# A change to a kernel

A Trainium2 kernel in Tile for eight cores. Each change is traced through the code before it is run; then its result is given, and at the end why.

## The inputs

From the reference program:

~~~python
D_MODEL = 1024
BATCH = 1
SEQ = 1024
DEPTH = 1
MIX_WIDTH = D_MODEL
RET_HEADS = 4
RET_DK = MIX_WIDTH // (2 * RET_HEADS)
RET_DV = MIX_WIDTH // (2 * RET_HEADS)
RET_WIDTH = RET_HEADS * RET_DV
RET_CHUNK = 128
DIFF_HEADS = 4
DIFF_DQK = MIX_WIDTH // (4 * DIFF_HEADS)
DIFF_DV = 2 * DIFF_DQK
DIFF_WIDTH = DIFF_HEADS * DIFF_DV
Q_BLOCK = 128
IN_SPLITS = [RET_HEADS * RET_DK, RET_HEADS * RET_DK, RET_WIDTH, RET_WIDTH,
             DIFF_HEADS * 2 * DIFF_DQK, DIFF_HEADS * 2 * DIFF_DQK, DIFF_WIDTH]
IN_COLS = sum(IN_SPLITS)
IN_OFFSETS = [int(o) for o in np.cumsum(IN_SPLITS)[:-1]]
PEER_HEADS = 8
PEER_TOPK = 16
N_KEYS = 128
N_EXPERTS = N_KEYS * N_KEYS
PEER_DQ = 256
PEER_TOKEN_BLOCK = 128
RMS_EPS = 1e-6
NEG_INF = -1e30
kernel_name = "hybrid_retnet_diffattn_peer"
_drawn_inputs = setup_float32
def setup_float32(seed: int = 0) -> dict:
    key = jax.random.key(0)
    ks = jax.random.split(key, 13)
    f = jnp.float32
    x = jax.random.normal(ks[0], (BATCH, SEQ, D_MODEL), f)
    norm_mix_g = 1.0 + 0.02 * jax.random.normal(ks[1], (DEPTH, D_MODEL), f)
    w_in = jax.random.normal(ks[2], (DEPTH, D_MODEL, IN_COLS), f) * D_MODEL ** -0.5
    diff_lambda = 0.1 * jax.random.normal(ks[3], (DEPTH, 4, DIFF_DQK), f)
    diff_subln_g = 1.0 + 0.02 * jax.random.normal(ks[4], (DEPTH, DIFF_DV), f)
    w_out = jax.random.normal(ks[5], (DEPTH, MIX_WIDTH, D_MODEL), f) * MIX_WIDTH ** -0.5
    norm_ffn_g = 1.0 + 0.02 * jax.random.normal(ks[6], (DEPTH, D_MODEL), f)
    peer_wq = jax.random.normal(ks[7], (DEPTH, D_MODEL, PEER_HEADS * PEER_DQ), f) * D_MODEL ** -0.5
    peer_subkeys = jax.random.normal(ks[8], (DEPTH, PEER_HEADS, 2, N_KEYS, PEER_DQ // 2), f) * (PEER_DQ // 2) ** -0.5
    peer_u = jax.random.normal(ks[9], (DEPTH, N_EXPERTS, D_MODEL), f) * D_MODEL ** -0.5
    peer_v = jax.random.normal(ks[10], (DEPTH, N_EXPERTS, D_MODEL), f) * PEER_TOPK ** -0.5
    final_norm_g = 1.0 + 0.02 * jax.random.normal(ks[11], (D_MODEL,), f)
    return {"x": x, "norm_mix_g": norm_mix_g, "w_in": w_in, "diff_lambda": diff_lambda,
            "diff_subln_g": diff_subln_g, "w_out": w_out, "norm_ffn_g": norm_ffn_g,
            "peer_wq": peer_wq, "peer_subkeys": peer_subkeys, "peer_u": peer_u,
            "peer_v": peer_v, "final_norm_g": final_norm_g}
def setup_float32(seed=0):
    import zlib
    import numpy as np
    out = dict(_drawn_inputs(seed))
    spreads = {}
    factors = {'diff_lambda': 7.069, 'diff_subln_g': 4.006, 'norm_ffn_g': 9.808, 'final_norm_g': 8.041}
    for name, (base, spread) in spreads.items():
        noise = np.random.default_rng([zlib.crc32(name.encode()), seed]).standard_normal(out[name].shape)
        drawn = base * np.exp(spread * noise) if base else spread * noise
        out[name] = __import__('jax').numpy.asarray(drawn.astype(out[name].dtype))
    for name, factor in factors.items():
        out[name] = (out[name] * factor).astype(out[name].dtype)
    return out
def setup_inputs():
    return {k: jnp.asarray(v).astype(jnp.bfloat16) for k, v in setup_float32(0).items()}
~~~

## The kernel

This version passes the check below. Parts that the changes do not touch are left out, as marked.

~~~python
from contextlib import ExitStack
import numpy as np
import ml_dtypes
import concourse.bass as bass
import concourse.tile as tile
from concourse import mybir
from concourse.replica_groups import get_hbm_peer
F32 = mybir.dt.float32
F16 = mybir.dt.float16
BF = mybir.dt.bfloat16
U16 = mybir.dt.uint16
OP = mybir.AluOpType
AF = mybir.ActivationFunctionType
AX = mybir.AxisListType
GROUPS = [list(range(8))]
SEG = [16 // (a + 1) for a in range(16)]
START = np.cumsum([0] + SEG)[:16]
NCAND = sum(SEG)
BIGNEG = -3.0e38
def input_shard_spec():
    return {}
def _tables():
# ... lines 23 to 44 left out
    dec = np.concatenate([startx.reshape(-1), dstartx.reshape(-1), iota16.reshape(-1)])
    return dict(
        dmask=dmask.astype(np.float16),
        causal=np.stack([causal, causT], 2).astype(ml_dtypes.bfloat16),
# ... lines 49 to 52 left out
        rep8=(np.arange(8)[:, None] == m[None, :] % 8).astype(ml_dtypes.bfloat16),
        ones=np.ones((128, 128), np.float16),
        idf=np.eye(128).astype(np.float16),
        idb=np.eye(128).astype(ml_dtypes.bfloat16),
        iotax=np.broadcast_to(np.arange(128)[None, :, None], (128, 128, 16)).astype(np.float16),
        dec=np.broadcast_to(dec[None], (128, dec.size)).astype(np.float16),
    )
def kernel(tc, ins, outs):
# ... lines 61 to 64 left out
    ET = mybir.EngineType
# ... lines 66 to 68 left out
    V, S, G, T = nc.vector, nc.scalar, nc.gpsimd, nc.tensor
    K = 1024
    def xchg(dst, src, stream, rearrange=None, repeat=None):
        with tc.collective(replica_groups=GROUPS, shared_outs=[dst], sems=1, stream=stream) as cc:
            (recv,) = cc.sems
            inc = cc.remote_dma_broadcast_einops(dst, src, remote_sem=recv, rearrange=rearrange, repeat=repeat)
            cc.wait_inc(recv, inc, acquire=[dst])
    with ExitStack() as es:
# ... lines 77 to 81 left out
        def bt(shape, dt, off, name):
            return big.tile(shape, dt, offset=int(off), name=name)
        def pa(shape, dt, name):
            return pools[0].tile(shape, dt, name=name, tag="a")
        def pb(shape, dt, name):
            return pools[1].tile(shape, dt, name=name, tag="b")
        idf = cst.tile([128, 128], F16, name="idf")
        idb = cst.tile([128, 128], BF, name="idb")
        gmix = cst.tile([128, 8], BF, name="gmix")
        gffn = cst.tile([128, 8], BF, name="gffn")
        xt = [bt([128, 2, 1024], BF, (96 + 4 * q) * K, f"x{q}") for q in range(2)]
        xv = x[0].rearrange("(i e two r) d -> e two r i d", e=2, two=2, r=64)
        def load_x(hf):
            for e in range(2):
                nc.sync.dma_start(
                    out=xt[hf][64 * e:64 * e + 64, :, :],
                    in_=xv[e, bass.ds(spar, 1), :, 2 * hf:2 * hf + 2, :].rearrange("o r i d -> (o r) i d"))
# ... lines 99 to 104 left out
        def load_w(s):
            return nc.sync.dma_start(out=wdst[s], in_=wv[s, :, :, bass.ds(shead, 1), :].rearrange("p k o c -> p k (o c)"))
        nc.scalar.dma_start(out=idb[:], in_=tab["idb"][:, :])
        nc.scalar.dma_start(out=gmix[:], in_=ins["norm_mix_g"][0].rearrange("(k p) -> p k", p=128), allow_slow_non_contiguous=True)
        wrm = cst.tile([128, 1], F32, name="wrm")
        G.memset(wrm[:], 0.0)
        epsT = cst.tile([128, 2], F32, name="epsT")
        G.memset(epsT[:, 0:1], 1e-6)
        G.memset(epsT[:, 1:2], 4e-6)
        def table(func, src=None):
            S.activation(out=wrm[:], in_=wrm[:] if src is None else src, func=func, scale=0.0, bias=epsT[:, 0:1])
        def rstd(dst, src, scale, bias):
            S.activation(out=dst, in_=src, func=AF.Sqrt, scale=scale, bias=bias)
            V.reciprocal(out=dst, in_=dst)
        table(AF.Sqrt)
        ones = cst.tile([128, 128], F16, name="ones")
        load_x(0)
        load_x(1)
        load_w(5)
        nc.sync.dma_start(out=idf[:], in_=tab["idf"][:, :])
        load_w(1)
        nc.sync.dma_start(out=ones[:], in_=tab["ones"][:, :])
        load_w(4)
        load_w(0)
# ... lines 129 to 156 left out
        dl = cst.tile([128, 4, 64], BF, name="dl")
        gsub = cst.tile([128, 1], BF, name="gsub")
        def load_misc():
            first = nc.sync.dma_start(out=dl[:], in_=ins["diff_lambda"][0:1, :, :].to_broadcast([128, 4, 64]))
            nc.sync.dma_start(out=gsub[:], in_=ins["diff_subln_g"][0].rearrange("(p o) -> p o", o=1), allow_slow_non_contiguous=True)
            nc.sync.dma_start(out=gffn[:], in_=ins["norm_ffn_g"][0].rearrange("(k p) -> p k", p=128), allow_slow_non_contiguous=True)
            nc.sync.dma_start(out=dmask[:], in_=tab["dmask"][bass.ds(spid, 1), :, :, :, :].rearrange("o p u d m -> (o p) u d m"))
            return first
        gmf = cst.tile([128, 8], F32, name="gmf")
        V.tensor_copy(out=gmf[:], in_=gmix[:])
        ss4 = cst.tile([128, 4], F32, name="ss4")
        rs4 = cst.tile([128, 4], F32, name="rs4")
        rs4h = cst.tile([128, 4], F32, name="rs4h")
# ... lines 170 to 172 left out
        V.memset(wz[:], 0.0)
        def warm(n, l=None, r=None, pool=None):
            ps = (pool or pa)([128, 512], F32, "warm")
            for _ in range(n):
                T.matmul(ps[:], l if l is not None else wz[:, 0:128], r if r is not None else wz[:], start=True, stop=True)
        def rewarm(n, pool=None):
            warm(n, ones[:], dmask[:, 0, :, :].rearrange("p d m -> p (d m)"), pool)
        def xpose(hf):
            for z in range(2):
                ps = (pb if hf == 0 else pa)([128, 4, 2, 128], BF, f"pt{hf}{z}")
                for k in range(4):
                    for j in range(2):
# ... lines 185 to 192 left out
        def norm_sq(js):
            for j in js:
                src = xt[j // 2][:, j % 2, :]
                junk = bt([128, 1024], BF, (167 + 2 * (j % 2)) * K, f"junk{j}")
                if j != 2:
                    S.activation(out=junk[:], in_=src, func=AF.Square, accum_out=ss4[:, j:j + 1])
                else:
                    V.scalar_tensor_tensor(out=junk[:], in0=src, scalar=1.0, in1=src, op0=OP.mult, op1=OP.mult, accum_out=ss4[:, j:j + 1])
        def norms():
            rstd(rs4[:], ss4[:], 1.0 / 1024, epsT[:, 0:1])
            table(AF.Exp, ss4[:, 0:1])
            V.tensor_scalar(out=rs4h[:], in0=rs4[:], scalar1=0.5, scalar2=None, op0=OP.mult)
        def norm_rows():
            pr = pa([128, 4, 128], F32, "prB")
            for j in range(4):
                dg = sm.tile([128, 128], F16, name="dg", bufs=4)
                V.tensor_scalar(out=dg[:], in0=idf[:], scalar1=rs4[:, j:j + 1], scalar2=None, op0=OP.mult)
                T.matmul(pr[:, j, :], ones[:], dg[:], start=True, stop=True)
            S.activation(out=rB[:], in_=pr[:].rearrange("p j m -> p (j m)"), func=AF.Copy)
        kr = [bt([128, 512], F16, (135 + u) * K, f"kr{u}") for u in range(2)]
        qr = bt([128, 512], F16, 137 * K, "qr")
        sil = bt([128, 4, 128], F32, 143 * K, "sil")
        def proj_mm(s, kts, ps=None):
            if ps is None:
                ps = pa([128, 512], F32, "pp")
            for kt in kts:
                T.matmul(ps[:], win[s][:, kt, :], xT[:, kt, :], start=kt == 0, stop=kt == 7)
            return ps
        def proj_ev(s, ps):
            if s == 1:
                return V.tensor_tensor(out=kr[0][:], in0=ps[:], in1=rB[:], op=OP.mult)
            elif s == 0:
                V.tensor_tensor(out=qr[:], in0=ps[:], in1=rB[:], op=OP.mult)
            elif s == 5:
                V.tensor_tensor(out=kA[0][0:64, :], in0=ps[0:64, :], in1=rB[0:64, :], op=OP.mult)
                return V.tensor_tensor(out=kB[0][64:128, :], in0=ps[64:128, :], in1=rB[64:128, :], op=OP.mult)
            else:
                V.scalar_tensor_tensor(out=qA[0:64, :], in0=ps[0:64, :], scalar=0.125, in1=rB[0:64, :], op0=OP.mult, op1=OP.mult)
                V.scalar_tensor_tensor(out=qB[64:128, :], in0=ps[64:128, :], scalar=0.125, in1=rB[64:128, :], op0=OP.mult, op1=OP.mult)
        def proj_vg(b):
            ps = pb([128, 384], F32, "pp")
            for kt in range(8):
                T.matmul(ps[:], xT[:, kt, b * 128:(b + 1) * 128], wvg[:, kt, :, :].rearrange("p s c -> p (s c)"), start=kt == 0, stop=kt == 7)
            vlast = S.activation(out=vv[0][:, b, :, 0:128], in_=ps[:, 0:256].rearrange("p (s c) -> p s c", s=2), func=AF.Copy, scale=rs4[:, b:b + 1])
            th = sm.tile([128, 128], F32, name="th", bufs=2)
            rg = sm.tile([128, 128], F32, name="rg", bufs=2)
            S.activation(out=th[:], in_=ps[:, 256:384], func=AF.Tanh, scale=rs4h[:, b:b + 1])
            V.tensor_scalar(out=rg[:], in0=ps[:, 256:384], scalar1=rs4[:, b:b + 1], scalar2=None, op0=OP.mult)
            V.scalar_tensor_tensor(out=sil[:, b, :], in0=th[:], scalar=1.0, in1=rg[:], op0=OP.add, op1=OP.mult)
            return vlast
        ysend = bt([128, 8, 2, 64], F16, 161 * K, "ysend")
        yrecv = bt([128, 2, 8, 64], F16, 163 * K, "yrecv")
        nlam = cst.tile([128, 1], F32, name="nlam")
        gsf = cst.tile([128, 1], F32, name="gsf")
        PT, smk = {}, {}
        halves = ((qA, kA, 96), (qB, kB, 32))
        def blk(i):
            return slice(i * 128, (i + 1) * 128)
        psS = {}
        def att_s(i, z):
            n = i + 1
            q_, k_, row = halves[z]
            ps = psS[i, z] = pa([128, 2, 512], F32, "psS")
            for u in range(2):
                if i:
                    T.matmul(ps[:, u, 0:i * 128], q_[:, blk(i)], k_[u][:, 0:i * 128], start=True, stop=True)
                T.matmul(ps[:, u, blk(i)], q_[:, blk(i)], k_[u][:, blk(i)], start=True, stop=False)
                T.matmul(ps[:, u, blk(i)], idb[:], causal[:, 0, u, :], start=False, stop=True)
            with nc.allow_low_precision("row max rounded to fp16"):
                V.tensor_reduce(out=nmw[z][i][:, row:row + 1], in_=ps[:, :, 0:n * 128], axis=AX.XY, op=OP.max, negate=True)
        def att_p(i, z):
            q_, k_, row = halves[z]
            pn = psS[i, z][:, 0, 0:128]
            T.matmul(pn, nmw[z][i][:], idf[:], start=True, stop=True)
            S.activation(out=q_[row:row + 1, blk(i)], in_=psS[i, z][row:row + 1, 0, 0:128], func=AF.Copy)
        def att_t(i, z):
            n = i + 1
            q_, k_, row = halves[z]
            ps = pa([128, 2, 4, 128], F32, "psT")
            for u in range(2):
                for kb in range(n):
                    T.matmul(ps[:, u, kb, :], k_[u][:, blk(kb)], q_[:, blk(i)], start=True, stop=kb != i)
                    if kb == i:
                        T.matmul(ps[:, u, kb, :], idb[:], causal[:, 1, u, :], start=False, stop=True)
            PT[i, z] = bt([128, 2, 4, 128], F16, (96 + 4 * i + 2 * z) * K, f"PT{i}{z}")
            S.activation(out=PT[i, z][:, :, 0:n, :], in_=ps[:, :, 0:n, :], func=AF.Exp)
        def att_r(i):
            n = i + 1
            smk[i] = bt([128, 2, 4, 128], F16, (145, 147, 167, 169)[i] * K, f"smk{i}")
            for u in range(2):
                ps = pb([128, 4, 128], F32, "pr")
                for kb in range(n):
                    T.matmul(ps[:, kb, :], kr[u][:, blk(kb)], qr[:, blk(i)], start=True, stop=True)
                V.tensor_tensor(out=smk[i][:, u, 0:n, :], in0=ps[:, 0:n, :], in1=dmask[:, u, 3 - i:4, :], op=OP.mult)
        class PoView:
            def __init__(self, r, d):
                self.r, self.d = r, d
            def __getitem__(self, k):
                p, z, c = k
                if isinstance(z, slice):
                    return self.d[p, z.start - 1:z.stop - 1, c]
                return self.d[p, z - 1, c] if z else self.r[p, c]
        pos = {}
        def att_av(i):
            late = i < 2
            if late:
                po = PoView(pb([128, 130], F32, "por"), pa([128, 2, 130], F32, "pod"))
            else:
                po = pb([128, 3, 130], F32, "po")
            kbs = [(u, kb) for u in range(2) for kb in range(i + 1)]
            for z in range(3):
# ... lines 304 to 307 left out
            if late:
                pos[i] = po
                return
            pos[i] = bt([128, 3, 130], F32, (112 + 2 * i) * K, f"pos{i}")
            if i % 2:
# ... lines 313 to 316 left out
        yy = [sm.tile([128, 2, 2, 128], F16, name="yy", bufs=2) for _ in range(2)]
        ssr = cst.tile([128, 4], F32, name="ssr")
        ssd = cst.tile([128, 4], F32, name="ssd")
        def jk():
            return sm.tile([128, 128], F16, name="jk", bufs=3)[:]
        def zrec(i):
            rz = sm.tile([128, 2], F32, name="rz", bufs=4)
            V.reciprocal(out=rz[:].unsqueeze(2), in_=pos[i][:, 1:3, 128:129])
            return rz
        def zlam(rz):
            V.tensor_tensor(out=rz[:, 1:2], in0=rz[:, 1:2], in1=nlam[:], op=OP.mult)
        def ret_sq(i):
            S.activation(out=jk(), in_=pos[i][:, 0, 0:128], func=AF.Square, accum_out=ssr[:, i:i + 1])
        def norm_a3():
            ret_sq(3)
            rz = zrec(3)
            zlam(rz)
            dy = pos[3][:, 1, 0:128]
            S.activation(out=dy, in_=dy, func=AF.Copy, scale=rz[:, 0:1])
            V.scalar_tensor_tensor(out=dy, in0=pos[3][:, 2, 0:128], scalar=rz[:, 1:2], in1=dy, op0=OP.mult, op1=OP.add)
        def norm_a2():
            rz = zrec(2)
            zlam(rz)
            dy, d2 = pos[2][:, 1, 0:128], pos[2][:, 2, 0:128]
            G.tensor_scalar(out=dy, in0=dy, scalar1=rz[:, 0:1], scalar2=None, op0=OP.mult)
            G.tensor_scalar(out=d2, in0=d2, scalar1=rz[:, 1:2], scalar2=None, op0=OP.mult)
            G.tensor_tensor(out=dy, in0=dy, in1=d2, op=OP.add)
        def root(t, sc, b):
            S.activation(out=t[:], in_=t[:], func=AF.Sqrt, scale=sc, bias=epsT[:, b:b + 1])
        def norm_0():
# ... lines 347 to 356 left out
            for j in (0, 1):
                V.scalar_tensor_tensor(out=dy[j][:], in0=pos[j][:, 2, 0:128], scalar=rz[j][:, 1:2], in1=dy[j][:], op0=OP.mult, op1=OP.add)
            for j in (0, 1):
                V.scalar_tensor_tensor(out=jk(), in0=dy[j][:], scalar=1.0, in1=dy[j][:], op0=OP.mult, op1=OP.mult, accum_out=ssd[:, j:j + 1])
# ... lines 361 to 375 left out
        def att_yT():
            pt = {(0, 0): pa([128, 2, 2, 128], F16, "pt0")}
            pt[0, 1] = pt[0, 0]
            for k in (1, 0):
                pt[1, k] = pb([128, 2, 128], F16, f"pt1{k}")
            for g, k in ((0, 0), (0, 1), (1, 1), (1, 0)):
                for j in range(2):
                    T.transpose(pt[g, k][:, k, j, :] if g == 0 else pt[g, k][:, j, :], yy[g][:, k, j, :], idf[:])
            def dst(g, k):
                return ysend[:, 4 * g:4 * g + 4, k, :].rearrange("p (j s) m -> p j s m", j=2)
            def src(g, k):
                return (pt[0, 0][:, k] if g == 0 else pt[g, k][:]).rearrange("p j (s m) -> p j s m", s=2)
            for k in range(2):
                V.tensor_scalar(out=dst(0, k), in0=src(0, k), scalar1=gsf[:] if k else 1.0, scalar2=None, op0=OP.mult)
            S.activation(out=dst(1, 1), in_=src(1, 1), func=AF.Copy, scale=gsf[:])
            return V.tensor_copy(out=dst(1, 0), in_=src(1, 0))
        uT = [bt([128, 8, 128], BF, 2 * K * (e + 4), f"uT{e}") for e in range(16)]
        uview = ins["peer_u"][0]
        un = {}
        def load_u(e1):
            un[e1] = bt([128, 1024], BF, (155, 157, 159, 171, 173, 175, 177, 179, 181, 120, 122, 165, 167, 169, 171, 173)[e1] * K, f"un{e1}")
            return nc.sync.dma_start(out=un[e1][:], in_=uview[bass.ds(spid * 2048 + e1 * 128, 128), :])
        def upose(e1, eng=None, late=False, pool=None):
            pt = (pool or pb)([128, 8, 128], BF, "pu")
            for kt in range(8):
                T.transpose(pt[:, kt, :], un[e1][:, kt * 128:(kt + 1) * 128], idb[:])
            eng = eng or ("a" if e1 % 2 else "v")
            def evac():
                if eng == "a":
                    S.activation(out=uT[e1][:], in_=pt[:], func=AF.Copy)
                else:
                    V.tensor_copy(out=uT[e1][:], in_=pt[:])
            if late:
                return evac
            evac()
        with tc.manual_schedule(engines={ET.PE, ET.Activation, ET.DVE}):
            warm(9)
            norm_sq((0, 1))
            xpose(0)
            xpose(1)
            norm_sq((2, 3))
            norms()
            warm(6)
        gfp = cst.tile([128, 128], BF, name="gfp")
        g8 = cst.tile([8, 128], BF, name="g8")
        rep8 = cst.tile([8, 128], BF, name="rep8")
        blk8 = cst.tile([128, 128], F32, name="blk8")
        blk4 = cst.tile([64, 64], F32, name="blk4")
        rep4 = cst.tile([4, 64], BF, name="rep4")
        g4 = cst.tile([4, 256], BF, name="g4")
        gfp4 = cst.tile([64, 256], BF, name="gfp4")
        gff = cst.tile([128, 8], F32, name="gff")
        ups = iter(range(16))
        def up(k=1, eng=None, pool=None):
            for _ in range(k):
                upose(next(ups), eng, pool=pool)
        def after(inst, dep):
            tc.add_manual_dep(inst.ins, dep.ins.name, mybir.DependencyInfo(mybir.DependencyClass.Sync, mybir.DependencyReason.DATA), reason="bulk loads follow the key/value exchange")
        remote = [(kA[1][0:64, :], kA[0][0:64, :]), (kB[1][64:128, :], kB[0][64:128, :]), (kr[1][:], kr[0][:]), (vv[1][:], vv[0][:])]
        with tc.manual_schedule(engines={ET.PE, ET.SP, ET.Activation, ET.DVE}):
# ... lines 436 to 440 left out
            def load_q(kt):
                return nc.sync.dma_start(out=wqs[:, kt, :], in_=wq[0, kt * 128:(kt + 1) * 128, :])
            def load_wo(q):
                return nc.sync.dma_start(out=wo[:, 2 * q:2 * q + 2, :], in_=wov[:, 2 * q:2 * q + 2, :])
            xown = bt([128, 1024], BF, 153 * K, "xown")
            p5 = proj_mm(5, range(8))
# ... lines 447 to 453 left out
            U = [(3, 0), (3, 1), (2, 0), (2, 1), (1, 0), (1, 1), (0, 0), (0, 1)]
            with tc.collective(replica_groups=GROUPS, shared_outs=[d for d, _ in remote], sems=4, stream="kv") as cc:
# ... lines 456 to 466 left out
                att_s(*U[1])
                proj_ev(0, proj_mm(0, range(8), pb([128, 512], F32, "pp")))
                lp = bt([128, 2, 64], F32, 183 * K, "lp")
                lsum = sm.tile([128, 2], F32, name="lsum")
                lex = sm.tile([128, 2], F32, name="lex")
                dl4 = dl[:].rearrange("p (a b) d -> p a b d", b=2)
                for n in range(4):
# ... lines 474 to 476 left out
                    if n == 0:
                        V.tensor_tensor(out=lp[:], in0=dl4[:, :, 0, :], in1=dl4[:, :, 1, :], op=OP.mult)
                        V.tensor_reduce(out=lsum[:], in_=lp[:], axis=AX.X, op=OP.add)
                    if n == 1:
                        S.activation(out=lex[:], in_=lsum[:], func=AF.Exp)
                        att_r(3)
                    if n == 2:
                        V.scalar_tensor_tensor(out=nlam[:], in0=lex[:, 1:2], scalar=-0.2, in1=lex[:, 0:1], op0=OP.add, op1=OP.subtract)
                        V.tensor_scalar(out=gsf[:], in0=gsub[:], scalar1=0.8, scalar2=None, op0=OP.mult)
                        V.tensor_copy(out=gff[:], in_=gffn[:])
# ... lines 487 to 544 left out
        xchg(yrecv[:], ysend[:], "y", rearrange="R p S k m -> S p k R m")
        vt = [bt([128, 1024], BF, 2 * K * e, f"v{e}") for e in range(16)]
        def load_v(e1):
            return nc.sync.dma_start(out=vt[e1][:], in_=ins["peer_v"][0][bass.ds(spid * 2048 + e1 * 128, 128), :])
        def skpose(q):
            pt = pb([128, 8, 128], BF, "pu")
            for kt in range(8):
                T.transpose(pt[:, kt, :], skn[:, q * 8 + kt, :], idb[:])
            dst = skT[:].rearrange("d a b -> d (a b)").rearrange("d (m j) -> d m j", j=16)[:, :, q * 8:q * 8 + 8]
            src = pt[:].rearrange("p j m -> p m j")
            if q:
                S.activation(out=dst, in_=src, func=AF.Copy)
            return lambda: V.tensor_copy(out=dst, in_=src)
        with tc.manual_schedule(engines={ET.PE, ET.Activation, ET.DVE}):
            up(2, "v", pa)
            x2h = bt([128, 1024], F16, 150 * K, "x2h")
            sx = sm.tile([128, 3], F32, name="sx", bufs=1)
            n_sq = 0
            for hf in range(2):
# ... lines 564 to 568 left out
                for o_, w in (((0, 512),) if hf == 0 else ((0, 256), (256, 256))):
                    c = slice(hf * 512 + o_, hf * 512 + o_ + w)
                    V.tensor_tensor(out=x2h[:, c], in0=px[:, o_:o_ + w], in1=xown[:, c], op=OP.add)
                    jx = bt([128, w], F16, (144 + hf) * K + o_ * 2, f"jx{hf}{o_}")
                    S.activation(out=jx[:], in_=x2h[:, c], func=AF.Square, accum_out=sx[:, n_sq:n_sq + 1])
                    n_sq += 1
            rx = sm.tile([128, 1], F32, name="rx", bufs=1)
            V.tensor_scalar(out=sx[:, 0:1], in0=sx[:, 0:1], scalar1=1.0 / 1024, scalar2=1e-6, op0=OP.mult, op1=OP.add)
            V.scalar_tensor_tensor(out=sx[:, 0:1], in0=sx[:, 1:2], scalar=1.0 / 1024, in1=sx[:, 0:1], op0=OP.mult, op1=OP.add)
            rstd(rx[:], sx[:, 2:3], 1.0 / 1024, sx[:, 0:1])
            dgx = sm.tile([128, 128], F16, name="dg", bufs=4)
            V.tensor_scalar(out=dgx[:], in0=idf[:], scalar1=rx[:], scalar2=None, op0=OP.mult)
            xnT = cst.tile([128, 8, 128], F16, name="xnT")
            skpose(1)
# ... lines 583 to 588 left out
            for kt in range(8):
                T.transpose(pxt[:, kt, :], x2h[:, kt * 128:(kt + 1) * 128], idf[:])
            pgf = pa([128, 512], F32, "pgf")
            T.matmul(pgf[:, 0:128], rep8[:], g8[:], start=True, stop=True)
# ... lines 593 to 602 left out
            for e1 in range(4):
                after(load_v(e1), xdone)
        with tc.manual_schedule(engines={ET.PE}):
            qT = bt([128, 16, 128], F16, 160 * K, "qT")
            Sc = bt([128, 16, 128], F32, 152 * K, "Sc")
            def q_mm(g):
                ps = pb([128, 4, 128], F32, "pq")
                for j in range(4):
                    hs = g * 4 + j
                    for kt in range(8):
                        T.matmul(ps[:, j, :], wqs[:, kt, hs * 128:(hs + 1) * 128], xnT[:, kt, :], start=kt == 0, stop=kt == 7)
                V.tensor_copy(out=qT[:, g * 4:g * 4 + 4, :], in_=ps[:])
            def s_mm(g):
                ps2 = pb([128, 4, 128], F32, "pq")
                for j in range(4):
                    hs = g * 4 + j
                    T.matmul(ps2[:, j, :], qT[:, hs, :], skT[:, hs, :], start=True, stop=True)
                S.activation(out=Sc[:, g * 4:g * 4 + 4, :], in_=ps2[:], func=AF.Copy)
            q_mm(0)
            x2T = bt([128, 8, 128], F16, 176 * K, "x2T")
            S.activation(out=x2T[:], in_=pxt[:], func=AF.Copy)
            V.tensor_copy(out=gfp[:], in_=pgf[:, 0:128])
            V.tensor_copy(out=gfp4[:], in_=pgf[0:64, 128:384])
            for g in range(1, 4):
                q_mm(g)
                s_mm(g - 1)
                up(3 if g < 3 else 2)
            dec = bt([128, 736], F16, 183 * K - 384, "dec")
            after(nc.sync.dma_start(out=dec[:], in_=tab["dec"][:, :]), xdone)
            iotax = bt([128, 128, 16], F16, 183 * K + 1536 - 384, "iotax")
            after(nc.sync.dma_start(out=iotax[:], in_=tab["iotax"][:, :, :]), xdone)
            vals = bt([128, 16, 16], F32, 180 * K, "vals")
            idxs = cst.tile([128, 16, 16], U16, name="idxs")
            cand = bt([128, 8, NCAND], F32, 181 * K, "cand")
            ctop = cst.tile([128, 8, 16], F32, name="ctop")
            cpos = cst.tile([128, 8, 16], U16, name="cpos")
            W3 = cst.tile([128, 3, 8, 16], F16, name="W3")
            WT = cst.tile([128, 3, 128], F16, name="WT")
            def topk():
                for hs in range(16):
                    S2 = sm.tile([128, 128], F32, name="S2", bufs=2)
                    V.max(out=vals[:, hs, 0:8], in_=Sc[:, hs, :])
                    V.match_replace(out=S2[:], in_to_replace=vals[:, hs, 0:8], in_values=Sc[:, hs, :], imm_value=BIGNEG)
                    V.max(out=vals[:, hs, 8:16], in_=S2[:])
                    V.max_index(out=idxs[:, hs, 0:8], in_max=vals[:, hs, 0:8], in_values=Sc[:, hs, :])
                    V.max_index(out=idxs[:, hs, 8:16], in_max=vals[:, hs, 8:16], in_values=S2[:])
                idf16 = sm.tile([128, 16, 16], F16, name="idf16", bufs=1)
                V.tensor_copy(out=idf16[:], in_=idxs[:])
                vh = vals[:].rearrange("p (h s) k -> p h s k", s=2)
                ih = idf16[:].rearrange("p (h s) k -> p h s k", s=2)
                for (a0, a1) in ((0, 1), (1, 2), (2, 3), (3, 4), (4, 5), (5, 8), (8, 16)):
                    n, na = SEG[a0], a1 - a0
                    o = int(START[a0])
                    V.tensor_tensor(
                        out=cand[:, :, o:o + n * na].rearrange("p h (a n) -> p h a n", a=na),
                        in0=vh[:, :, 0, a0:a1].unsqueeze(3).to_broadcast([128, 8, na, n]),
                        in1=vh[:, :, 1, 0:n].unsqueeze(2).to_broadcast([128, 8, na, n]),
                        op=OP.add)
                for h in range(8):
                    c2 = sm.tile([128, NCAND], F32, name="c2", bufs=2)
                    V.max(out=ctop[:, h, 0:8], in_=cand[:, h, :])
                    V.match_replace(out=c2[:], in_to_replace=ctop[:, h, 0:8], in_values=cand[:, h, :], imm_value=BIGNEG)
                    V.max(out=ctop[:, h, 8:16], in_=c2[:])
                    V.max_index(out=cpos[:, h, 0:8], in_max=ctop[:, h, 0:8], in_values=cand[:, h, :])
                    V.max_index(out=cpos[:, h, 8:16], in_max=ctop[:, h, 8:16], in_values=c2[:])
                ce = sm.tile([128, 8, 16], F32, name="ce", bufs=1)
                V.tensor_tensor(out=ce[:], in0=ctop[:], in1=ctop[:, :, 0:1].to_broadcast([128, 8, 16]), op=OP.subtract)
                S.activation(out=ce[:], in_=ce[:], func=AF.Exp)
                csum = sm.tile([128, 8], F32, name="csum", bufs=1)
                V.tensor_reduce(out=csum[:], in_=ce[:], axis=AX.X, op=OP.add)
                crec = sm.tile([128, 8], F32, name="crec", bufs=1)
                V.reciprocal(out=crec[:], in_=csum[:])
                V.tensor_tensor(out=W3[:, 0, :, :], in0=ce[:], in1=crec[:].unsqueeze(2).to_broadcast([128, 8, 16]), op=OP.mult)
                pf = sm.tile([128, 8, 16], F16, name="pf", bufs=1)
                V.tensor_copy(out=pf[:], in_=cpos[:])
                d1 = sm.tile([128, 8, 15], F16, name="d1", bufs=1)
                V.tensor_tensor(out=d1[:], in0=ih[:, :, 0, 1:16], in1=ih[:, :, 0, 0:15], op=OP.subtract)
                startx = dec[:, 0:240].rearrange("p (a k) -> p a k", k=16)
                dstartx = dec[:, 240:480].rearrange("p (a k) -> p a k", k=16)
                iota16 = dec[:, 480:736].rearrange("p (a k) -> p a k", k=16)
                ge = bt([128, 8, 16, 16], F16, 164 * K, "ge")
                tmp = bt([128, 8, 16, 16], F16, 168 * K, "tmpd")
                bsum = sm.tile([128, 8, 16], F16, name="bsum", bufs=1)
                isum = sm.tile([128, 8, 16], F16, name="isum", bufs=1)
                def b4(ap, n):
                    return ap.unsqueeze(1).to_broadcast([128, 8, n, 16])
                with nc.allow_low_precision("small exact integers"):
                    V.tensor_tensor(out=ge[:, :, 0:15, :], in0=pf[:].unsqueeze(2).to_broadcast([128, 8, 15, 16]), in1=b4(startx, 15), op=OP.is_ge)
                    V.tensor_tensor(out=tmp[:, :, 0:15, :], in0=ge[:, :, 0:15, :], in1=b4(dstartx, 15), op=OP.mult)
                    V.tensor_reduce(out=bsum[:], in_=tmp[:, :, 0:15, :].rearrange("p h a k -> p h k a"), axis=AX.X, op=OP.add)
                    V.tensor_tensor(out=bsum[:], in0=pf[:], in1=bsum[:], op=OP.subtract)
                    V.tensor_tensor(out=tmp[:, :, 0:15, :], in0=ge[:, :, 0:15, :], in1=d1[:].unsqueeze(3).to_broadcast([128, 8, 15, 16]), op=OP.mult)
                    V.tensor_reduce(out=isum[:], in_=tmp[:, :, 0:15, :].rearrange("p h a k -> p h k a"), axis=AX.X, op=OP.add)
                    V.tensor_tensor(out=W3[:, 1, :, :], in0=isum[:], in1=ih[:, :, 0, 0:1].to_broadcast([128, 8, 16]), op=OP.add)
                    V.tensor_tensor(out=ge[:], in0=bsum[:].unsqueeze(2).to_broadcast([128, 8, 16, 16]), in1=b4(iota16, 16), op=OP.is_equal)
                    V.tensor_tensor(out=tmp[:], in0=ge[:], in1=ih[:, :, 1, :].unsqueeze(3).to_broadcast([128, 8, 16, 16]), op=OP.mult)
                    V.tensor_reduce(out=W3[:, 2, :, :], in_=tmp[:].rearrange("p h a k -> p h k a"), axis=AX.X, op=OP.add)
            def wpose():
                ptw = pb([128, 3, 128], F16, "ptw")
                for q in range(3):
                    T.transpose(ptw[:, q, :], W3[:, q, :, :].rearrange("p h k -> p (h k)"), idf[:])
                V.tensor_copy(out=WT[:], in_=ptw[:])
            act = bt([128, 8, 16, 128], F16, 112 * K, "act")
            def u_mm(e1):
                for hf in range(2):
                    ps = pa([128, 512], F32, "pact")
                    for kt in range(8):
                        T.matmul(ps[:], uT[e1][:, kt, :], xall[:, :, kt, hf * 64:(hf + 1) * 64], start=kt == 0, stop=kt == 7)
                    S.activation(
                        out=act[:, 4 * hf:4 * hf + 4, e1, :].rearrange("p i (r t) -> p i r t", t=16),
                        in_=ps[:].rearrange("p (r i t) -> p i r t", r=8, i=4), func=AF.Gelu)
                if e1 + 4 < 16:
                    load_v(e1 + 4)
            gdst = [bt([128, 8, 16, 16], F16, (40 + 4 * i) * K, f"gdst{i}") for i in range(8)]
            orecv = [bt([128, 8, 16, 8], F16, (144 + 2 * i) * K, f"orecv{i}") for i in range(8)]
            frecv = [bt([128, 8, 128], BF, (160 + 2 * i) * K, f"frecv{i}") for i in range(7)]
            frecv.append(bt([64, 8, 256], BF, 178 * K, "frecv7"))
            oh = [[bt([128, 128, 16], F16, (72 + 8 * j + 4 * q) * K, f"oh{q}{j}") for j in range(2)] for q in range(2)]
            oview4 = out[0].rearrange("(r i a) (k c) -> i (a k) r c", r=8, i=8, c=256)
            oview = out[0].rearrange("(r i a) (k c) -> i (a k) r c", r=8, i=8, c=128)
            gs, cc_ = {}, [None]
            def g_prep(i):
                tsl = slice(16 * i, 16 * i + 16)
                def bc(q):
                    return WT[:, q, tsl].unsqueeze(1).to_broadcast([128, 128, 16])
                A, B = oh[0][i % 2], oh[1][i % 2]
                V.tensor_tensor(out=A[:], in0=iotax[:], in1=bc(1), op=OP.is_equal)
                V.tensor_tensor(out=A[:], in0=A[:], in1=bc(0), op=OP.mult)
                V.tensor_tensor(out=B[:], in0=iotax[:], in1=bc(2), op=OP.is_equal)
                gs[i] = bt([128, 8, 16, 16], F16, (88, 92, 88, 92, 32, 36, 88, 92)[i] * K, f"gs{i}")
            def g_tq(i, tq):
                A, B = oh[0][i % 2], oh[1][i % 2]
                gsv = gs[i][:].rearrange("p s e t -> p (s e) t")
                pg = pb([128, 4, 128], F32, "pg")
                for tt in range(4):
                    T.matmul(pg[:, tt, :], B[:, :, tq * 4 + tt], A[:, :, tq * 4 + tt], start=True, stop=True)
                S.activation(out=gsv[:, :, tq * 4:tq * 4 + 4], in_=pg[:].rearrange("p t e -> p e t"), func=AF.Copy)
            def g_send(i):
                cc = cc_[0]
                inc = cc.remote_dma_broadcast_einops(gdst[i][:], gs[i][:], remote_sem=cc.sems[i], rearrange="R p S e t -> S p R e t")
                cc.wait_inc(cc.sems[i], inc, acquire=[gdst[i][:]])
            def g_mul(i):
                for eh in range(2):
                    av = act[:, i, eh * 8:eh * 8 + 8, :].rearrange("p e (r t) -> p e r t", t=16)
                    V.tensor_tensor(out=av, in0=av, in1=gdst[i][:, :, eh * 8:eh * 8 + 8, :].rearrange("p r e t -> p e r t"), op=OP.mult)
            def v_mm(i):
                os_ = bt([128, 8, 16, 8], F16, (96 + 2 * (i % 2)) * K, f"os{i}")
                def evac(po, d0, n, eng):
                    src = po[:, 0:n, :].rearrange("p k (s t) -> p k s t", t=16)
                    dst = os_[:, :, :, d0:d0 + n].rearrange("p s t k -> p k s t")
                    if eng:
                        V.tensor_copy(out=dst, in_=src)
                    else:
                        S.activation(out=dst, in_=src, func=AF.Copy)
                last = i == 7
                for db in range(8):
                    single = last and db >= 6
                    if db % 2 == 0 or single:
                        po = pa([128, 2, 128], F32, "pv")
                    pd = 0 if single else db % 2
                    for e1 in range(16):
                        T.matmul(po[:, pd, :], vt[e1][:, db * 128:(db + 1) * 128], act[:, i, e1, :], start=e1 == 0, stop=e1 == 15)
                    if single:
                        evac(po, db, 1, db == 7)
                    elif db % 2:
                        evac(po, db - 1, 2, db % 4 == 3)
                    if db % 2 and i + 6 < 8:
                        g_tq(i + 6, db // 2)
                    if db == 2 and i + 1 < 8:
                        g_mul(i + 1)
                    if db == 2 and i:
                        r_add(i - 1)
                    if db == 4 and i + 7 < 8:
                        g_prep(i + 7)
                    if db == 0 and i >= 2:
                        r_out(i - 2)
                        r_send(i - 2)
                    if db == (5 if last else 6) and i:
                        r_sq(i - 1)
                    if last and db == 6:
                        r_out(6)
                cc = cc_[0]
                inc = cc.remote_dma_broadcast_einops(orecv[i][:], os_[:], remote_sem=cc.sems[8 + i], rearrange="R p S t k -> S p R t k")
                cc.wait_inc(cc.sems[8 + i], inc, acquire=[orecv[i][:]])
                if i + 6 < 8:
                    g_send(i + 6)
            fin = {}
            def r_add(i):
                o = (100 + 4 * (i % 3)) * K
                a1 = bt([128, 4, 128], F16, o, f"a1_{i}")
                a2 = bt([128, 2, 128], F16, o + 1024, f"a2_{i}")
                ft = bt([128, 128], F16, o + 1536, f"ft{i}")
                fg = bt([128, 128], F32, o + 2048, f"fg{i}")
                rv = orecv[i][:].rearrange("p r t k -> p r (t k)")
                V.tensor_tensor(out=a1[:], in0=rv[:, 0:4, :], in1=rv[:, 4:8, :], op=OP.add)
                V.tensor_tensor(out=a2[:], in0=a1[:, 0:2, :], in1=a1[:, 2:4, :], op=OP.add)
                V.tensor_tensor(out=fg[:].rearrange("p (t k) -> p t k", k=8), in0=a2[:, 0, :].rearrange("p (t k) -> p t k", k=8),
                                in1=x2T[:, :, 16 * i:16 * i + 16].rearrange("p k t -> p t k"), op=OP.add)
                V.tensor_tensor(out=ft[:], in0=a2[:, 1, :], in1=fg[:], op=OP.add)
                fin[i] = ft
            def r_sq(i):
                o = (100 + 4 * (i % 3)) * K
                ft = fin[i]
                w = 2 if i == 7 else 1
                n = 128 // w
                pft = pb([n, w, 128], F16, "pft")
                for q in range(w):
                    T.transpose(pft[:, q, :], ft[:].rearrange("p (m w) -> p w m", w=w)[:, q, :], idf[:])
                sf = sm.tile([n, 1], F32, name=f"sf{w}", bufs=2)
                jf = bt([n, 128 * w], F16, o + 2560, f"jf{i}")
                src = pft[:].rearrange("p w c -> p (w c)")
                S.activation(out=jf[:], in_=src, func=AF.Square, accum_out=sf[:])
                fin[i] = (src, sf)
            def r_out(i):
                o = (100 + 4 * (i % 3)) * K
                src, sf = fin[i]
                w = 2 if i == 7 else 1
                n = 128 // w
                pss = pb([n, 1], F32, "pss")
                T.matmul(pss[:], (blk4 if i == 7 else blk8)[:], sf[:], start=True, stop=True)
                rf = sm.tile([n, 1], F32, name=f"rf{w}", bufs=2)
                rstd(rf[:], pss[:], 1.0 / 1024, epsT[0:n, 0:1])
                fo = bt([n, 128 * w], BF, o + 3072, f"fo{i}")
                V.scalar_tensor_tensor(out=fo[:], in0=src, scalar=rf[:], in1=(gfp4 if i == 7 else gfp)[:], op0=OP.mult, op1=OP.mult)
                fin[i] = fo
            def r_send(i):
                fo = fin[i]
                cc = cc_[0]
                inc = cc.remote_dma_broadcast_einops(frecv[i][:], fo[:], remote_sem=cc.sems[16 + i], repeat="R p c -> S p R c")
                cc.wait_inc(cc.sems[16 + i], inc, acquire=[frecv[i][:]])
                nc.sync.dma_start(out=oview4[i] if i == 7 else oview[i], in_=frecv[i][:])
            u_mm(0)
            s_mm(3)
            topk()
            for e1 in range(1, 10):
                u_mm(e1)
            wpose()
            outs_ = [t[:] for t in gdst + orecv + frecv]
            with tc.collective(replica_groups=GROUPS, shared_outs=outs_, sems=24, stream="m") as cc, tc.manual_schedule(engines={ET.PE, ET.Activation, ET.DVE, ET.Pool}):
                cc_[0] = cc
                g_prep(0)
                for e1 in range(10, 16):
                    u_mm(e1)
                    if e1 == 15:
                        table(AF.Sqrt, act[:, 7, 15, 0:1])
                    if e1 < 15:
                        g_prep(e1 - 9)
                    for tq in range(4):
                        g_tq(e1 - 10, tq)
                    g_send(e1 - 10)
                g_prep(6)
                g_mul(0)
                for i in range(8):
                    v_mm(i)
                r_send(6)
                r_add(7)
                r_sq(7)
                r_out(7)
                r_send(7)
~~~

## The check

Each version is built for the chip and then run in the instruction-level simulator with its race detector on. The run must end, and the outputs must be finite and agree with the reference within bounds. A version can fail by a data race, a semaphore race, a deadlock, NaN or inf, wrong values, a read of memory that it has not written, or a refusal by the build. The simulator fills memory that was never written with NaN and refuses most reads of bytes that still belong to an earlier tile. Tile gives a tile its slot at its first write; tiles of one tag take their slots in the order in which the code first writes them, while other ready work may be reordered; a deadlock over slots is found when the kernel is built.

## Change 1, to the kernel above

~~~diff
--- before.py
+++ after.py
@@ -800,14 +800,26 @@
                                 in1=x2T[:, :, 16 * i:16 * i + 16].rearrange("p k t -> p t k"), op=OP.add)
                 V.tensor_tensor(out=ft[:], in0=a2[:, 1, :], in1=fg[:], op=OP.add)
                 fin[i] = ft
-            def r_sq(i):
+            def r_res():
+                ps = pb([64, 2, 128], F32, "pfs")
+                xs = x2T[:, :, 112:128].rearrange("p (k w) t -> p w t k", w=2)
+                for q in range(2):
+                    T.matmul(ps[:, q, :], xs[:, q, :, :], idf[:], start=q == 0, stop=False)
+                return ps
+            def r_sum(ps):
+                a1 = bt([128, 4, 128], F16, 104 * K, "a1_7")
+                rv = orecv[7][:].rearrange("p r t k -> p r (t k)")
+                V.tensor_tensor(out=a1[:], in0=rv[:, 0:4, :], in1=rv[:, 4:8, :], op=OP.add)
+                for q in range(2):
+                    for r in range(4):
+                        T.matmul(ps[:, q, :], a1[:, r, :].rearrange("p (m w) -> p w m", w=2)[:, q, :], idf[:], start=False, stop=q == 1 and r == 3)
+            def r_sq(i, pft=None):
                 o = (100 + 4 * (i % 3)) * K
-                ft = fin[i]
                 w = 2 if i == 7 else 1
                 n = 128 // w
-                pft = pb([n, w, 128], F16, "pft")
-                for q in range(w):
-                    T.transpose(pft[:, q, :], ft[:].rearrange("p (m w) -> p w m", w=w)[:, q, :], idf[:])
+                if pft is None:
+                    pft = pb([n, w, 128], F16, "pft")
+                    T.transpose(pft[:, 0, :], fin[i][:], idf[:])
                 sf = sm.tile([n, 1], F32, name=f"sf{w}", bufs=2)
                 jf = bt([n, 128 * w], F16, o + 2560, f"jf{i}")
                 src = pft[:].rearrange("p w c -> p (w c)")
@@ -855,7 +867,9 @@
                 for i in range(8):
                     v_mm(i)
                 r_send(6)
-                r_add(7)
-                r_sq(7)
+                pfs = r_res()
+                warm(8, ones[:], vt[0][:, 0:512])
+                r_sum(pfs)
+                r_sq(7, pfs)
                 r_out(7)
                 r_send(7)
~~~

### Trace

1. The diff, in order.
   - New `r_res()`: a tile `pfs` [64, 2, 128] F32 from `pb` (tag "b"). Two matmuls read `x2T[:, :, 112:128]` and `idf`.
   - New `r_sum(ps)`: SBUF tile `a1_7` at 104 K, one VectorE add over `orecv[7]`, and eight accumulating matmuls into `ps`.
   - `r_sq(i, pft=None)`: uses a handed-in PSUM tile, or allocates `pft` and does one transpose. The `ft` local and the `q` loop go.
   - Tail: `r_add(7)` and `r_sq(7)` become `r_res`, eight `warm` matmuls on `ones` and `vt[0]` (pool `pa`), `r_sum`, `r_sq(7, pfs)`.

2. Does the residual land in the right places? The old path stored `ft` as (t k), with index t*8+k, and `"p (m w) -> p w m"` with w=2 split it into m = t*4 + k//2 and w = k%2. The new view `"p (k w) t -> p w t k"` takes old k = 2k'+w, with free order t then k', so column m = t*4+k'.
   - First: q=0, m=0 is t=0, k=0, old index 0 = 2*0+0.
   - Middle: q=1, m=21 is t=5, k'=1, so k=3 and old index 43 = 2*21+1.
   - Last: q=1, m=63 is t=15, k=7, old index 127 = 2*63+1.
   
   The token slice 112:128 is 16*7 to 16*7+16. The placement agrees.

3. Is the product the transpose? The Trainium skill's TensorE page gives `lhsT.T @ rhs`. `lhsT` is `xs[:, q, :, :]`, 128 partitions and 16*4 = 64 columns; `rhs` is `idf` [128, 128]. So out[m, c] = xs[c, m], shape [64, 128], equal to `ps[:, q, :]`. In `r_sum`, `a1[:, r, :]` viewed `"p (m w) -> p w m"` gives [128, 64] at step 2, and the output is again [64, 128].

   The old sum was the four quarters of `a1` plus the residual; the new one adds r = 0..3 and the residual in fp32. Rounding moves only slightly and towards precision, since `a2` and `ft` were F16 roundings.

4. Are the operands legal? `xs` and `idf` are both F16. The pair BF stationary with F16 moving occurs in `v_mm` (`vt` BF with `act` F16). The warm pair is the reverse, `ones` F16 with `vt[0]` BF; neither is fp32, and both are 2-byte types.

   The stationary view has two free dims: t at step 1, count 16, and k' at step 256 elements, count 4. They cannot merge. The partition stays in dim 0, 256 fits the 16-bit step, and an operand encoding holds several step/count pairs. Moving operands of this form are printed (`xall[:, :, kt, hf * 64:(hf + 1) * 64]`); no printed stationary one has two unmerged dims. That remains a small builder risk with no line showing a refusal.

5. Do the accumulation bits work? `start=q == 0` is true once. The output starts a [64, 2, 128] F32 tile of 1024 bytes per partition, inside one 2 KiB bank.
   - q=0: `first_mm` clears the bits of the whole bank on quadrants 0 and 1, then writes columns 0..127 and sets their bits.
   - q=1, `start=False`: columns 128..255 have clear bits, so they are overwritten with the residual and set. This is the idiom the skill's PSUM page describes: `first_mm` only on the first matmul in the bank, with later groups on disjoint columns.
   - `r_sum`, q=0 r=0 through q=1 r=3: all `start=False`, all bits set, eight additions.
   
   All matmuls cover the same 64 partitions, so no inactive partition of a quadrant comes in. Stale data from the bank's former tile is never added, because both column halves are overwritten first.

6. Columns 0..127 never get `stop=True`, since `stop=q == 1 and r == 3`. Could the later read be wrong? The skill says `last_mm` acts as 0x0 and a synchronised read of a partial sum is allowed. Values are complete after the eighth matmul.

7. Can `warm(8, ...)` clear those bits? Its `start=True` clears a bank. It allocates `(pool or pa)([128, 512], F32, "warm")`, a live tile separate from `pfs`, filling 2048 bytes, one whole bank. PSUM tiles are padded to a bank, and `pfs` is live until its last reader. The bits survive. `vt[0][:, 0:512]` matches the 512 output columns.

8. Is `vt[0]` still its own at that time? It occupies 0..2 K. Printed later tiles include `gs` at 32 K and up, `gdst` from 40 K, `oh` from 72 K, `os` at 96 and 98 K. None reaches 0..2 K, and `v_mm(7)` itself reads `vt[0]`. `ones` lies in `cst` and is fully loaded by DMA. `x2T` spans 176..178 K; `frecv` 0..6 end at 174 K and `frecv7` begins at 178 K. No overlap.

9. The `a1_7` bytes: 4*128*2 = 1024 at 104 K. For i=7 the old offset was 100 + 4*(7%3) = 104 K, so it is the same place. The former user was i=4, whose `fo4` is at 107 K and `a1_4` at 104 K; `a1_4` was last read within `r_add(4)`, VectorE work traced far earlier. `jf7` sits at +2560 with 512 bytes, `fo7` at +3072. `r_add` now runs for 0..6 only, so the name is not used twice.

10. Who orders `orecv[7]` before the add? `cc.wait_inc(cc.sems[8 + i], inc, acquire=[orecv[i][:]])` at the end of `v_mm(7)`. The new add is the first reader and is traced after that acquire. The PE matmuls then read `a1`, a tracked tile. The removed `r_add(7)` carried no wait of its own. No semaphore index changes.

11. Slots of tag "b". Sequence at the tail: `pft` of 6 (db 5), `pss` of 6 (db 6), then `pfs`, then `pss` of 7. Before, it was `pft` 6, `pss` 6, `pft` 7, `pss` 7: the same number and order. If two slots exist, `pfs` waits for the Sqrt of `pss` 6 on ScalarE, traced inside `v_mm(7)`. `fo6` needs the Sqrt and reciprocal of `pss` 6, whose matmul is already ahead on PE. `pss` 7 then takes the slot of `pft` 6 while `pfs` lives, as with the old `pft`. No cycle.

    Tag "a": the warm tile follows the `pv` tiles of db 6 and 7, evacuated by ScalarE and VectorE ahead of everything new. That evacuation depends on nothing later on PE.

12. The readers of `pfs`: Square on ScalarE into `jf7` with `accum_out=sf[:]`, then `fo` on VectorE. `fo` needs `rf`, which needs `pss`, which needs `sf`; the two engines cannot be in the bank together, and PE's last write precedes Square by dependency. `fo` has one PSUM tensor input, `src` F32 [64, 256], with `gfp4` in SBUF. The F16 `jf7` sees the same magnitudes as before.

13. `r_sq(i)` for 0..6: w=1, `fin[i][:]` is `ft` [128, 128], transposed into `pft[:, 0, :]`. With w=1 the old view was the identity, so nothing changes. For 7, `fin[7]` is first set in `r_sq` and then read by `r_out`. No unset name remains.

14. Weighing. No fault was found in layout, bits, slots, bytes or waits. The riskiest new access is the q=1 residual matmul with `start=False`, closed by `start=q == 0` clearing the whole bank over the same two quadrants. The two-dim stationary view is the second risk, a build refusal without support in the printed lines. The forecast is a pass.

Verdict before the run: it passes the check (chance of passing: 86 in 100).

### Result

The version was refused by the build.

~~~text
AssertionError: matmul: the stationary operand (lhsT) lowers to [[1024, 128], [1, 16], [256, 4]], which must be a [K, M] pattern with exactly one free dimension (got 3 dims including the partition dim); slice or rearrange lhsT so its free dims merge (the compiler back end: "RHS AP can only have one free dimension")
~~~

## Trying a fix

Step 4 left this as a risk: `xs[:, q, :, :]` in `r_res` keeps `[1, 16]` and `[256, 4]` apart, beside the partition pair `[1024, 128]`. A repair can first copy the slice in (t k) order, so each stationary half has step 2, count 64; `a1` already does.

~~~diff
--- before.py
+++ after.py
@@ -803,7 +803,9 @@
             def r_res():
                 ps = pb([64, 2, 128], F32, "pfs")
-                xs = x2T[:, :, 112:128].rearrange("p (k w) t -> p w t k", w=2)
+                xr = bt([128, 128], BF, 105 * K, "xr7")
+                V.tensor_copy(out=xr[:].rearrange("p (t k) -> p t k", k=8), in_=x2T[:, :, 112:128].rearrange("p k t -> p t k"))
+                xs = xr[:].rearrange("p (m w) -> p w m", w=2)
                 for q in range(2):
-                    T.matmul(ps[:, q, :], xs[:, q, :, :], idf[:], start=q == 0, stop=False)
+                    T.matmul(ps[:, q, :], xs[:, q, :], idf[:], start=q == 0, stop=False)
                 return ps
             def r_sum(ps):
~~~

Both stationary halves now have one free dimension, step 2 and count 64, and column m still holds t = m//4, k = 2*(m%4)+q. The BF copy is not exact: it rounds `x2T`, which is F16. `xr7` takes 256 bytes at 105 K, where `a2_7` lay, clear of `a1_7` below and `jf7` above. The copy waits only on earlier VectorE work. What remains is a fault hidden by the refusal, such as the mixed-type warm pair or the group whose first half has no stop. Chance of passing: 87 in 100.

The patched version passed the check.

The pass confirms that with `xr7` the build accepts both stationary halves and that the values hold; the patched version was not run on a chip. The patch cures the fault for the check. "The copy waits only on earlier VectorE work" is too narrow: its input `x2T` was written by `S.activation`. Given up is the direct TensorE read of `x2T`; the copy now stands in VectorE's queue behind that engine's evacuations of `v_mm(7)`. `G.tensor_copy` could make the same copy.

## Why change 1 failed

The rule comes from the message: the stationary operand must be a `[K, M]` pattern with exactly one free dimension. Two dims merge only if the outer step equals the inner step times the inner count; t outside k' would have to step 4*256 = 1024. Before the change `x2T` was rearranged only as a VectorE operand in `r_add`, and the PE transpose took its halves from the contiguous `ft`.

On a chip. The build refuses this version, so no program exists and nothing reaches a chip.

The trace in hindsight. Step 4 went wrong. It described the refused pattern exactly and then let it pass because "an operand encoding holds several step/count pairs". That general statement about operands was assumed to cover `lhsT`. Its comparison, `xall[:, :, kt, hf * 64:(hf + 1) * 64]`, is a moving operand and proves nothing for a stationary one.

The printed code gave the warning: its stationary operands have one free dim, such as `win[s][:, kt, :]`, `vt[e1][:, db * 128:(db + 1) * 128]` and the single-stride `B[:, :, tq * 4 + tt]`. The step noticed that no printed stationary operand has two unmerged dims, yet step 14 ranked this as second risk behind the `start=False` matmul, and the forecast was a pass. The patched version passed with that `start=False` matmul kept.

The trace named no second fault, and the run of the patched version showed none.

To carry over. When a change feeds a rearranged view to a matmul as `lhsT`, write out its step and count per dim and check that the free dims merge into one; a multi-dim moving operand elsewhere is no evidence for the stationary side.
